# A change to a kernel

A Trainium2 kernel in raw Bass. Each change is traced through the code before it is run; then its result is given, and at the end why.

## The inputs

From the reference program:

~~~python
D_MODEL = 1024
BATCH = 1
SEQ = 256
DEPTH = 2
MIX_WIDTH = D_MODEL
N_MIXERS = 4
GROUP_WIDTH = MIX_WIDTH // N_MIXERS
N_GROUP_HEADS = 4
HEAD_DIM = GROUP_WIDTH // N_GROUP_HEADS
SHORT_CONV_WIDTH = 3
CHUNK = 128
IDX_HEADS = 4
IDX_DIM = 64
TOPK_MAX = 256
CONF_CONV_WIDTH = 31
Q_BLOCK = 128
ROPE_THETA = 10000.0
FFN_HIDDEN = -(-8 * D_MODEL // (3 * 256)) * 256
NORM_EPS = 1e-6
LN_EPS = 1e-5
NEG = -1e30
SPLIT_SIZES = (GROUP_WIDTH, GROUP_WIDTH, GROUP_WIDTH,
               GROUP_WIDTH, GROUP_WIDTH,
               GROUP_WIDTH, GROUP_WIDTH, GROUP_WIDTH,
               IDX_HEADS * IDX_DIM, IDX_DIM, IDX_HEADS,
               GROUP_WIDTH, GROUP_WIDTH)
IN_COLS = sum(SPLIT_SIZES)
DEPTH_2 = 1
GRID_W = 64
CTX_LEN = 256
D_MIX = D_MODEL
D_MLSTM = D_MIX // 2
MLSTM_HEADS = 4
MLSTM_DH = D_MLSTM // MLSTM_HEADS
QKV_BLOCK = 4
N_QKV_BLOCKS = D_MLSTM // QKV_BLOCK
CONV_K = 3
D_FOURIER = D_MIX - D_MLSTM
FOURIER_GROUPS = 4
D_IN_PROJ = 2 * D_MLSTM + D_FOURIER
def setup_inputs(seed=0):
    out = dict(first_inputs(seed))
    for name, value in second_inputs(seed + 1).items():
        if name != "x":
            out[name + "_2"] = value
    return out
def setup_inputs(seed=0):
    import zlib
    import numpy as np
    out = dict(_drawn_inputs(seed))
    spreads = {}
    factors = {'gmlp_ln_b': 3.81,
     'b_conf': 3.083,
     'g_post_ffn_2': 4.79,
     'mlstm_norm_w_2': 2.848,
     'b_router_group_2': 2.685,
     'b_router_expert_2': 5.661}
    for name, (base, spread) in spreads.items():
        noise = np.random.default_rng([zlib.crc32(name.encode()), seed]).standard_normal(out[name].shape)
        drawn = base * np.exp(spread * noise) if base else spread * noise
        out[name] = jnp.asarray(drawn.astype(out[name].dtype))
    for name, factor in factors.items():
        out[name] = (out[name] * factor).astype(out[name].dtype)
    return out
~~~

## The kernel

This version passes the check below. Parts that the changes do not touch are left out, as marked.

~~~python
from contextlib import ExitStack
import numpy as np
import concourse.bass as bass
from concourse import mybir
F32, F32R, I32 = mybir.dt.float32, mybir.dt.float32r, mybir.dt.int32
ALU = mybir.AluOpType
ACT = mybir.ActivationFunctionType
AX = mybir.AxisListType
P = 128
T = 256
NT = T // P
D = 1024
KD = D // P
DEPTH = 2
# ... lines 15 to 29 left out
DH = MW // MH
# ... lines 31 to 34 left out
QUAD = 4
OVER = QUAD
NPASS = NE + OVER
GRID_W, POS_BASE, ROPE_THETA = 64, 10000.0, 10000.0
# ... lines 39 to 49 left out
K_ID, K_COS, K_SIN = 0, P, P + 2 * HD
# ... lines 51 to 68 left out
N_SCRATCH = 13400
class Banks:
    def __init__(self):
        self.count, self.at = [0] * 8, {}
    def add(self, bank, *names, times=1):
        for name in names:
            self.at[name] = (bank, self.count[bank])
            self.count[bank] += times
# ... lines 77 to 92 left out
def second_banks():
# ... lines 94 to 101 left out
    for n in range(4):
        b.add(n, f"tl{n}")
# ... lines 104 to 131 left out
    for n in range(4):
        b.add(4 + n, f"t2{n}")
# ... lines 134 to 136 left out
    for n in range(4):
        b.add(4 + n, f"first{n}")
# ... lines 139 to 143 left out
    b.add(5, "eD1", times=2 * NPASS - 1)
    b.add(6, "e6", times=6 * NPASS // QUAD)
    b.add(7, "e7", times=10 * NPASS // QUAD)
# ... lines 147 to 161 left out
    def ready(self, eng, name, i=0):
        bank, n = self.index(name, i)
        eng.wait_ge(self.filled[bank], n + 1)
    def moved(self, ins, name):
        ins.then_inc(self.drained[self.plan.at[name][0]], 1)
    def arrived(self, eng, name, i=0):
        bank, n = self.index(name, i)
        eng.wait_ge(self.drained[bank], n + 2)
# ... lines 170 to 186 left out
def build(nc, a, out):
    ctx = ExitStack()
    with ctx:
# ... lines 190 to 213 left out
        rstd = sb("rstd", [P, 8])
        table_i = ctx.enter_context(nc.sbuf_tensor("table_i", [P, QUAD + 1], I32))
        half = sb("half", [P, 8])
        scratch = sb("scratch", [P, N_SCRATCH])
# ... lines 218 to 230 left out
        ident = const[:, K_ID:K_ID + P]
# ... lines 232 to 295 left out
        xn2 = again.take(NT, D)
# ... lines 297 to 306 left out
        t1, t2, t3, t4 = (again.take(NT) for _ in range(4))
# ... lines 308 to 328 left out
        ctx_x = Region(scratch, N_SCRATCH, ctx_at).take(NT, D)
# ... lines 330 to 352 left out
        gpost = [xn2[0:2, 1, :], scratch[0:2, 2 * BLOCK:2 * BLOCK + D]]
# ... lines 354 to 365 left out
        ada_in, before_ada = m_in + [sem("ada4_in"), sem("ada5_in")], (2 * DEPTH, 2 * DEPTH, DEPTH, DEPTH, 0, 0)
# ... lines 367 to 373 left out
        ss_ready, rstd_ready, xn_ready = sem("ss_ready"), sem("rstd_ready"), sem("xn_ready")
# ... lines 375 to 400 left out
        def layer_results(l):
            return Results(filled, drained, LAY, [l * n for n in LAY.count])
        M01, M23 = 32 * DEPTH + 32, 16 * DEPTH + 32
        sec = Results(filled, drained, SEC, [DEPTH * n for n in LAY.count])
        B1, B0 = NFB // 2, (NFB + 1) // 2
        @block.sync
        def _(sp):
# ... lines 408 to 410 left out
            with sp.Fori(0, DEPTH) as l:
# ... lines 412 to 428 left out
                sp.wait_ge(drained[3], l * LAY.count[3] + 1)
# ... lines 430 to 454 left out
            for s in range(ADA):
                if s == 4:
                    sp.wait_ge(block_used[1], B1 * DEPTH + 1)
                if s == 5:
                    sp.wait_ge(filled[3], DEPTH * LAY.count[3])
# ... lines 460 to 462 left out
            sp.wait_ge(drained[3], DEPTH * LAY.count[3] + 1)
            sp.dma_start(gfin, a["g_final"].partition_broadcast(P)).then_inc(pos_in, 16)
            for t in range(NT):
                sp.dma_start(ctx_x[:, t, :], a["ctx"][t * P:(t + 1) * P, :]).then_inc(ctx_in, 16)
# ... lines 467 to 484 left out
            def load(src, c, q, after=True):
                if after:
                    i, kind = divmod(c - 4, 3)
                    sec.ready(sp, ("eG", "eU", "eD1")[kind], 2 * (QUAD * q + i))
# ... lines 489 to 512 left out
        def _(pe):
            def chain(out_, pairs, first=True, last=True):
                for n, (lhsT, rhs) in enumerate(pairs):
                    ins = pe.matmul(out_, lhsT, rhs, start=first and n == 0, stop=last and n == len(pairs) - 1,
                                    skip_group_check=not (first and last))
                return ins
            def split_chain(out_, pairs, first=True, last=True):
                n = len(pairs)
                for i, ((xh, xl), (wh, wl)) in enumerate(pairs):
                    pe.matmul(out_, xh, wh, start=first and i == 0, stop=False, skip_group_check=True)
                    pe.matmul(out_, xh, wl, start=False, stop=False, skip_group_check=True)
                    ins = pe.matmul(out_, xl, wh, start=False, stop=last and i == n - 1, skip_group_check=True)
                return ins
            pe.wait_ge(const_in, 16)
            with pe.Fori(0, DEPTH) as l:
# ... lines 528 to 530 left out
                def transposes(name, ready):
                    for t in range(NT):
                        pe.wait_ge(xn_ready, ready + t)
                        for b in range(2):
                            job = f"{name}_{t}{b}"
                            res.room(pe, job)
                            for k in range(4):
                                c = (4 * b + k) * P
                                ins = pe.transpose(to(job)[:, k * P:(k + 1) * P], xn[:, t, c:c + P], ident)
# ... lines 540 to 578 left out
                for t in range(NT):
# ... lines 580 to 582 left out
                    for c in range(3):
                        ins = pe.transpose(to(job)[:, c * P:(c + 1) * P],
                                           ri[:, t, 2 * c:2 * c + 2, :].rearrange("p h d -> p (h d)"), ident)
# ... lines 586 to 605 left out
                for t in range(NT):
                    for g in range(2):
                        ins = pe.transpose(to("cvT")[:, t * T + g * P:t * T + (g + 1) * P],
                                           conv[:, g, t * P:(t + 1) * P], ident)
                res.done(ins, "cvT")
                for t in range(NT):
# ... lines 612 to 614 left out
                    for c in range(4):
                        ins = pe.transpose(to(job)[:, c * P:(c + 1) * P],
                                           rq[:, t, 2 * c:2 * c + 2, :].rearrange("p h d -> p (h d)"), ident)
# ... lines 618 to 637 left out
                def mixed_rows(job, part, t):
                    for k in range(2):
                        ins = pe.transpose(to(job)[:, k * T + t * P:k * T + (t + 1) * P],
                                           ycat[:, t, part, k * P:(k + 1) * P], ident)
# ... lines 642 to 649 left out
                for g in range(2):
                    for t in range(NT):
                        ins = pe.transpose(to("cnT")[:, g * T + t * P:g * T + (t + 1) * P],
                                           conv_n[:, t, g * P:(g + 1) * P], ident)
                res.done(ins, "cnT")
                def out_proj(ks, first, last):
                    for n in range(4):
                        t, c = n // 2, n % 2
                        if first:
# ... lines 659 to 664 left out
                        ins = split_chain(bank[n][:, :], pairs, first, last)
                        if last:
# ... lines 667 to 671 left out
                for job, t, u in (("pT0", 0, 0), ("pT1a", 1, 0), ("pT1b", 1, 1)):
                    pe.wait_ge(exp_ready, 8 * l + 4 * t + 4)
                    res.room(pe, job)
                    for h in range(H):
                        ins = pe.transpose(to(job)[:, h * P:(h + 1) * P], lg[t][:, h, u * P:(u + 1) * P], ident)
# ... lines 677 to 710 left out
                def down(slot, j, i, first=False, last=False):
# ... lines 712 to 714 left out
                    for n in range(4):
                        t, c = n // 2, n % 2
                        if first:
                            res.room(pe, f"y{n}")
                        o = GU + j * D + c * 512
                        ins = split_chain(bank[n][:, :], [((a2[:, 0, j, t * P:(t + 1) * P], a2[:, 1, j, t * P:(t + 1) * P]),
                                                           (fw_h[:, 1 - slot, o:o + 512], fw_l[:, slot, o:o + 512]))], first, last)
                        if last:
# ... lines 723 to 728 left out
                down(0, 0, 0, first=True)
# ... lines 730 to 740 left out
                down(0, 1, NFB - 1, last=True)
# ... lines 742 to 744 left out
            with pe.Fori(0, 2) as i:
                for s in range(ADA):
                    sec.room(pe, f"ada{s}", i)
                    wh, wl = (w.rearrange("p (k n) -> p k n", k=KD) for w in (ada_h[s % 2][:, :], ada_l[s]))
                    for j in (1, 2, 3, 0):
                        if j:
                            pe.wait_ge(ada_lo, 3 * (ADA * i + s) + j)
                        else:
                            pe.wait_ge(ada_first, ADA * i + s + 1)
                        ins = split_chain(bank[s][0:2, :], [((cs2[:, 0, k, :], cs2[:, 1, k, :]), (wh[:, k, :], wl[:, k, :]))
                                                            for k in (2 * j, 2 * j + 1)], j == 1, j == 0)
                    sec.done(ins, f"ada{s}")
            for s in range(ADA):
                sec.arrived(pe, f"ada{s}", 1)
            sec.room(pe, "modT")
            for n, row in enumerate((0, 1, 3, 4)):
                for k in range(KD):
                    ins = pe.transpose(to("modT")[:, 2 * (KD * n + k):2 * (KD * n + k) + 2],
                                       modrow[:, row * D + k * P:row * D + (k + 1) * P], ident[0:2, 0:2])
            sec.done(ins, "modT")
            def gate(q):
                pe.wait_ge(gate_rows, q + 1)
                for n in (2 * q, 2 * q + 1):
                    o = (2 + 3 * q) * D + (n % 2) * 512
# ... lines 769 to 775 stand in the diff
                        if t == 0:
                            sec.room(pe, f"{name}{n}")
# ... lines 778 to 791 stand in the diff
            pe.wait_ge(w2_first, 2)
            pe.wait_ge(w2_lo, 2)
            for q, (hh, hl) in enumerate(((hc_h, h_l), (h1_h, hl_l))):
                for j in range(MH):
                    at = slice(j * P, (j + 1) * P)
                    if q == 0:
                        sec.room(pe, f"xm{j}")
                    for n in range(4):
                        if j == 0:
                            pe.wait_ge(h2_ready, 4 * q + n + 1)
                        ins = split_chain(to(f"xm{j}")[:, q * T:(q + 1) * T],
                                          [((wh[:, k, at], wl[:, k, at]), (hh[:, k, :], hl[:, k, :])) for k in (2 * n, 2 * n + 1)],
                                          n == 0, n == 3)
                    if q == 1:
                        sec.done(ins, f"xm{j}")
            wh, wl = columns(1, z_h)
            pe.wait_ge(w2_lo, 6)
            for q in range(2):
                sec.room(pe, f"z{q}")
                for g in range(2):
                    at = slice((2 * q + g) * P, (2 * q + g + 1) * P)
                    ins = split_chain(to(f"z{q}")[:, g * T:(g + 1) * T],
                                      [((wh[:, k, at], wl[:, k, at]), (h1_h[:, k, :], hl_l[:, k, :])) for k in range(KD)])
                sec.done(ins, f"z{q}")
# ... lines 816 to 865 left out
            for c in range(4):
                pe.transpose(to("rT")[:, c * ROWS:(c + 1) * ROWS], rr[0:ROWS, c * P:(c + 1) * P], ident[0:ROWS, 0:ROWS])
            for t in range(NT):
                ins = pe.transpose(to("rT")[:, (4 + t) * ROWS:(5 + t) * ROWS], cum[0:ROWS, CTX + t * P:CTX + (t + 1) * P],
                                   ident[0:ROWS, 0:ROWS])
            sec.done(ins, "rT")
            def head_scores(h):
                sec.room(pe, f"rb{h}")
                for d in range(2):
                    r = 32 * d + h
                    ins = pe.matmul(to(f"rb{h}")[:, d * T:(d + 1) * T], ident[0:ROWS, r:r + 1].to_broadcast([ROWS, P]),
# ... lines 877 to 902 left out
            for n in range(2):
                pe.wait_ge(m_in[n], M01 + 32)
            def out_proj2(ks, first, last):
                for n in range(4):
                    t, c = n // 2, n % 2
                    if first:
                        sec.room(pe, f"wo{n}")
                    ins = chain(bank[n][:, :],
                                [(yT[:, k, t * P:(t + 1) * P],
                                  m[:, k // 4, (k % 4) * D + c * 512:(k % 4) * D + (c + 1) * 512]) for k in ks], first, last)
                    if last:
                        sec.done(ins, f"wo{n}")
            for p in range(2):
                sec.arrived(pe, f"fy{p}")
            out_proj2((4, 5, 6, 7), True, False)
            for p in range(2):
                pe.wait_ge(hn_ready, 1)
                sec.room(pe, f"hT{p}")
                for g in range(2):
                    for t in range(NT):
                        h = 2 * p + g
                        ins = pe.transpose(to(f"hT{p}")[:, g * T + t * P:g * T + (t + 1) * P],
                                           h_rows[:, t, h * DH:(h + 1) * DH], ident)
                sec.done(ins, f"hT{p}")
# ... lines 927 to 933 stand in the diff
            for t in range(NT):
                sec.room(pe, f"rt{t}")
                sec.done(chain(to(f"rt{t}")[:, 0:NG + NE], [(h_rt[:, k, t * P:(t + 1) * P], w_rt[:, k, :]) for k in range(KD)]),
                         f"rt{t}")
            pe.wait_ge(chosen_ready, 1)
            sec.room(pe, "rank")
            before, ones = const[:, K_BEFORE:K_BEFORE + P], const[:, K_ONES:K_ONES + P]
            chain(to("rank")[:, 0:NE], [(before, chosen[:, 0, :])])
            chain(to("rank")[:, NE:2 * NE], [(ones, chosen[:, 0, :]), (before, chosen[:, 1, :])])
            sec.done(chain(to("rank")[:, 2 * NE:3 * NE], [(ones, chosen[:, t, :]) for t in range(NT)]), "rank")
            def gather(bank_, side, c):
                for kk in range(2):
                    k = 2 * c + kk
                    pairs = [(xn_p[:, t, k * P:(k + 1) * P], choice[:, side, t, :]) for t in range(NT) for xn_p in (xn_h, xn_l)]
                    for n, (lhsT, rhs) in enumerate(pairs):
                        ins = pe.matmul(bank_[:, kk * T:(kk + 1) * T], lhsT, rhs, start=n == 0, stop=n == 3)
                return ins
            def transposed_choice(bank_, side, n, i):
                for t in range(NT):
# ... lines 953 to 960 stand in the diff
                    for part in range(2):
                        ins = pe.matmul(bank[n][:, :], choice_t[:, i, t * P:(t + 1) * P],
                                        y2[:, part, c * 512:(c + 1) * 512], start=first and part == 0,
                                        stop=last and part == 1, skip_group_check=True)
                    if last:
                        sec.done(ins, f"ye{n}")
            def expert_pass(q, i, final=False):
                p, side = QUAD * q + i, i // 2
                more = not (final and i >= 2)
                for kind, name in enumerate(("eG", "eU")):
                    pe.wait_ge(lo_ready, 12 * p + 4 * kind + 4)
                    if kind == 0 and i % 2 == 0:
                        pe.wait_ge(xg_ready, 4 * (2 * q + side) + 4)
                    sec.room(pe, name, 2 * p)
                    o = (3 * i + kind) % 4
                    wh, wl = (v.rearrange("p (k n) -> p k n", k=KD) for v in (w_h[:, kind, :], w_l[:, o, :]))
                    xs = [xg[:, side, part, :, (i % 2) * P:(i % 2 + 1) * P] for part in range(2)]
                    sec.done(split_chain(to(name)[:, :], [((xs[0][:, k, :], xs[1][:, k, :]), (wh[:, k, :], wl[:, k, :]))
                                                          for k in range(KD)]), name)
                if more:
                    if i % 2 == 0:
# ... lines 982 to 998 stand in the diff
                pe.wait_ge(lo_ready, 12 * p + 12)
                sec.arrived(pe, "e6", 6 * q + HIDDEN_T[i])
                o = (3 * i + 2) % 4
                for c, name in enumerate(("eD0", "eD1")):
                    sec.room(pe, name, 2 * p)
                    pairs = []
                    for j in range(4):
                        at = slice(j * D + c * 512, j * D + (c + 1) * 512)
                        pairs.append(((aT2[:, 0, j, :], aT2[:, 1, j, :]), (w_h[:, 2, at], w_l[:, o, at])))
                    sec.done(split_chain(to(name)[:, :], pairs), name)
                if more and i % 2:
                    for n, (name, at) in enumerate((("e6", 6 * q + CHOSEN_T6[i]), ("e7", 10 * q + CHOSEN_T7[i]))):
                        sec.room(pe, name, at)
                        sec.done(transposed_choice(to(name), 1 - side, n, (i + 1 + n) % QUAD), name)
            pe.wait_ge(choice_ready, 1)
            for c in range(4):
                sec.room(pe, f"first{c}")
                sec.done(gather(to(f"first{c}"), 0, c), f"first{c}")
            for n in range(2):
                sec.room(pe, f"first_sT{n}")
                sec.done(transposed_choice(to(f"first_sT{n}"), 0, n, n), f"first_sT{n}")
            pe.wait_ge(y_zero, 3)
            scatter(QUAD - 1, first=True)
# ... lines 1022 to 1025 left out
            with pe.If(pe.value_load(table_i[0:1, OVER:OVER + 1], min_val=0, max_val=OVER) > 0):
                for i in range(QUAD):
                    expert_pass(NE // QUAD, i, final=True)
                sec.arrived(pe, "eD1", 2 * NPASS - 2)
            sec.arrived(pe, "eD1", 2 * NE - 2)
            scatter(QUAD - 1, last=True)
        @block.scalar
        def _(act):
            act.wait_ge(x_in, 16 * NT)
            with act.Fori(0, DEPTH) as l:
# ... lines 1036 to 1038 left out
                def copy(job, dst, src, func=ACT.Copy, last=True):
                    ins = act.activation(dst, src, func)
                    if last:
# ... lines 1042 to 1046 left out
                def rounded_first(dst, src):
                    for n in range(4):
                        at = slice(n * 1024, (n + 1) * 1024)
                        act.activation(dst[:, at], src[:, at], ACT.Copy).then_inc(w1_hi, 1)
                def rounded_in(dst, src, subs):
                    for n in subs:
                        at = slice(n * 1024, (n + 1) * 1024)
                        act.activation(dst[:, at], src[:, at], ACT.Copy).then_inc(in_hi, 1)
                squares(lambda t: act.wait_ge(drained[2 * t + 1], l * LAY.count[2 * t + 1] + 1))
# ... lines 1056 to 1073 left out
                def vqi_copy(t):
                    res.ready(act, f"vqi{t}")
                    copy(None, zi[:, t, 0:256], to(f"vqi{t}")[:, 256:512], last=False)
# ... lines 1077 to 1132 left out
                for job, dst in (("pT0", pT0), ("pT1a", pT1[:, 0]), ("pT1b", pT1[:, 1])):
                    res.ready(act, job)
                    copy(job, dst, to(job)[:, :].rearrange("p (h q) -> p h q", h=H))
# ... lines 1136 to 1159 left out
            def copy(job, dst, src):
                sec.ready(act, job)
                sec.moved(act.activation(dst, src, ACT.Copy), job)
# ... lines 1163 to 1170 left out
            act.wait_ge(block_used[1], B1 * DEPTH + 1)
            for n in range(2 * ADA):
                if n == 1:
                    act.wait_ge(drained[3], DEPTH * LAY.count[3] + 1)
                    for t in range(NT):
                        act.activation(xn2[:, 0, :], x[:, t, :], ACT.Square, accum_out=ss[:, t:t + 1]).then_inc(ss_ready, 1)
                        act.wait_ge(ss_ready, 4 * DEPTH + t + 1)
# ... lines 1178 to 1182 left out
            for n, (src, o) in enumerate(((ctx_x, 2), (x, 0))):
                for t in range(NT):
                    act.activation(xn2[:, 0, :], src[:, t, :], ACT.Square, accum_out=ss[:, o + t:o + t + 1])\
                       .then_inc(ss_ready, 1)
                    act.wait_ge(ss_ready, 4 * DEPTH + 2 + 2 * n + t + 1)
            def rounded_columns(s, high):
                act.wait_ge(m_in[s], (M01, M01, M23)[s] + 16)
                for j in range(4):
                    at = slice(j * 1024, (j + 1) * 1024)
                    act.activation(high[:, at], m[:, s, at], ACT.Copy).then_inc(w2_hi, 1)
            sec.ready(act, "ada4", 1)
            rounded_columns(0, xm_h)
            def gate(q):
                for n in (2 * q, 2 * q + 1):
                    copy(f"gate{n}", gb[:, q, (n % 2) * 512:(n % 2 + 1) * 512], to(f"gate{n}")[:, :])
            gate(0)
            def modulated(name, dst, kind, row, high=None):
                def rounded_rows(n):
                    sec.arrived(act, f"{name}{n}")
                    act.activation(high[:, 2 * n:2 * n + 2, :], dst[:, 2 * n:2 * n + 2, :], ACT.Copy).then_inc(h2_rounded, 1)
                for n in range(4):
                    sec.ready(act, f"{name}{n}")
                    for k in range(2):
                        f = 2 * n + k
                        ins = act.activation(dst[:, f, :], to(f"{name}{n}")[:, k * T:(k + 1) * T], ACT.Identity,
# ... lines 1208 to 1213 stand in the diff
            act.wait_ge(mod_ready, 1)
            modulated("tc", hC, 0, 1, hc_h)
            gate(1)
            modulated("tl", hT, 0, 0, h1_h)
            sec.ready(act, "ada5", 1)
            rounded_columns(1, z_h)
            act.wait_ge(zeros_ready, 1)
            for j in range(MH):
                copy(f"xm{j}", xmp[:, j, :, 1:1 + CTX], to(f"xm{j}")[:, :].rearrange("p (s t) -> p s t", s=2))
            for q in range(2):
                sec.ready(act, f"z{q}")
                sec.moved(act.activation(szT[:, 2 * q:2 * q + 2, :], to(f"z{q}")[:, :].rearrange("p (g t) -> p g t", g=2),
                                         ACT.Silu), f"z{q}")
            for j in range(MH):
                act.wait_ge(pre_ready, j + 1)
                act.activation(actT[:, j, :].rearrange("p (s t) -> p s t", s=2), pre[:, j % 2], ACT.Silu,
                               bias=prm2[:, C2_CONVB + j:C2_CONVB + j + 1]).then_inc(act_ready, 1)
            for n in range(12):
                if n % 3 < 2:
                    copy(f"qkv{n}", qkvT[:, n % 3, n // 3, :], to(f"qkv{n}")[:, :])
            rounded_columns(2, u_h)
            sec.ready(act, "gates")
            act.activation(gi[0:ROWS, :], to("gates")[0:ROWS, :], ACT.Identity, bias=prm2[0:ROWS, C2_IG:C2_IG + 1])
            sec.moved(act.activation(gf[0:ROWS, :], to("gates")[64:64 + ROWS, :], ACT.Copy), "gates")
# ... lines 1238 to 1271 left out
            def result_squares(name):
                for n in range(4):
                    sec.ready(act, f"{name}{n}")
                    act.activation(xn2[:, n // 2, (n % 2) * 512:(n % 2 + 1) * 512], bank[n][:, :], ACT.Square,
                                   accum_out=ss[:, n:n + 1]).then_inc(ss_ready, 1)
            result_squares("wo")
            for t in range(NT):
                act.wait_ge(x_ready, 2 + t + 1)
                act.activation(xn2[:, t, :], x[:, t, :], ACT.Square, accum_out=ss[:, t:t + 1]).then_inc(ss_ready, 1)
            modulated("t2", h_rt, 2, 0)
# ... lines 1282 to 1311 left out
            def expert_pass(q, i, final=False):
# ... lines 1313 to 1319 left out
                sec.ready(act, "e6", 6 * q + HIDDEN_T[i])
                act.activation(aT2[:, 0].rearrange("p j s -> p (j s)"), to("e6")[:, :], ACT.Copy).then_inc(hidden_rounded, 1)
                up = not (final and i == QUAD - 1)
                for c in range(2):
                    if c and up:
                        rounded(q, 3 * i + 4, (0,))
                    if more:
                        tokens = "e7", 1 - side, 2 * (i % 2) + c, 2 * p + 4 + c, 10 * q + PIECES[i][c]
# ... lines 1328 to 1330 left out
                for c, name in enumerate(("eD0", "eD1")):
# ... lines 1332 to 1336 left out
                if more and i % 2:
                    for n, name in enumerate(("e6", "e7")):
                        choices(name, (i + 1 + n) % QUAD, p + 1 + n)
            for c in range(4):
                gathered(f"first{c}", 0, c, c, 0)
                rounded_tokens(f"first{c}", 0, c, c, 0)
# ... lines 1343 to 1354 left out
        def _(dve):
            dve.memset(half[:, :], -0.5).then_inc(half_ready, 1)
            dve.wait_ge(const_in, 16)
            with dve.Fori(0, DEPTH) as l:
# ... lines 1359 to 1364 left out
                def norm(n):
                    for t in range(NT):
                        dve.wait_ge(rstd_ready, 4 * l + 2 * n + t + 1)
                        dve.tensor_scalar(xn[:, t, :], x[:, t, :], rstd[:, t:t + 1], None, ALU.mult).then_inc(xn_ready, 1)
                def gained_piece(name, gain, dst, n):
# ... lines 1370 to 1373 left out
                    res.moved(dve.tensor_tensor(dst[:, 4 * b:4 * b + 4, t * P:(t + 1) * P],
# ... lines 1375 to 1453 left out
                for r in range(TOPK // 8):
# ... lines 1455 to 1473 left out
                    if r == 6:
                        dve.wait_ge(norm_rstd, 2 * l + 1)
                        for t in range(NT):
                            dve.tensor_scalar(zg[:, t, G:2 * G], zg[:, t, G:2 * G], bnag[:, t, 0:1], rstd[:, 2 + t:3 + t],
# ... lines 1478 to 1508 left out
                for t in range(NT):
                    ins = dve.tensor_scalar(conv_n[:, t, :], to("cvT")[:, t * T:(t + 1) * T], bnag[:, 2 + t, 0:1],
                                            rstd[:, 4 + t:5 + t], ALU.subtract, ALU.mult)
# ... lines 1512 to 1568 left out
                    if n:
                        rest_of_h(n - 1)
                rest_of_h(3)
                rest_of_block(0, 0, range(4, 6))
                def ffn_hidden(j, i):
                    dve.wait_ge(silu_ready, 2 * NFB * l + 2 * i + j + 1)
                    dve.tensor_tensor(sga[:, j, :], sga[:, j, :], to(f"gu{j}")[:, T:2 * T], ALU.mult).then_inc(a_step, 1)
                    dve.wait_ge(a_step, 4 * (NFB * l + i) + 2 * j + 1)
                    dve.tensor_copy(a2[:, 0, j, :], sga[:, j, :]).then_inc(a_step, 1)
                    dve.wait_ge(a_step, 4 * (NFB * l + i) + 2 * j + 2)
                    res.moved(dve.tensor_tensor(a2[:, 1, j, :], sga[:, j, :], f32(a2[:, 0, j, :]), ALU.subtract), f"gu{j}")
                with dve.Fori(0, B1) as r:
                    for s in range(2):
                        ffn_hidden(0, 2 * r + s)
                        rest_of_block(1 - s, 2 * r + s + 1, range(0, 4))
                        ffn_hidden(1, 2 * r + s)
                        rest_of_block(1 - s, 2 * r + s + 1, range(4, 6))
                for j in range(2):
                    ffn_hidden(j, NFB - 1)
                add_to_x("y")
                assert S.n == DVE_STEPS, S.n
            S = Steps(dve, dve_step, DEPTH * DVE_STEPS)
            def to(job):
                return bank[SEC.at[job][0]]
# ... lines 1593 to 1602 stand in the diff
            dve.tensor_tensor(cs2[:, 1], cs, f32(cs2[:, 0]), ALU.subtract).then_inc(cs_ready, 1)
            def rest_of_chunk(i, s):
                for j in range(1, 4):
                    at = slice(j * 1024, (j + 1) * 1024)
                    dve.wait_ge(ada_hi, 4 * (ADA * i + s) + j + 1)
                    dve.tensor_tensor(ada_l[s][:, at], ada_w[s][:, at], f32(ada_h[s % 2][:, at]), ALU.subtract).then_inc(ada_lo, 1)
            def add_rows(i, s):
                sec.ready(dve, f"ada{s}", i)
                part = modrow[:, (ADA * i + s) * 512:(ADA * i + s + 1) * 512]
                sec.moved(dve.tensor_tensor(part, part, bank[s][0:2, :], ALU.add), f"ada{s}")
            rest_of_chunk(0, 0)
            dve.wait_ge(rows_in, 16)
            for n in range(2 * ADA):
                if n + 1 < 2 * ADA:
                    rest_of_chunk((n + 1) // ADA, (n + 1) % ADA)
                if n == 3:
                    dve.wait_ge(drained[3], DEPTH * LAY.count[3] + 1)
                    dve.wait_ge(pos_in, 32)
                    dve.wait_ge(rstd_ready, 4 * DEPTH + 2)
                    for t in range(NT):
                        S.then(dve.scalar_tensor_tensor(x[:, t, :], x[:, t, :], rstd[:, t:t + 1], gfin, ALU.mult, ALU.mult))
                        dve.tensor_tensor(x[:, t, :], x[:, t, :], pos[:, t, :], ALU.add).then_inc(x_ready, 1)
                add_rows(n // ADA, n % ADA)
            for s in range(ADA):
                sec.arrived(dve, f"ada{s}", 1)
            dve.wait_ge(gains_in, 32)
            for q in range(2):
                part = modrow[:, (2 + 3 * q) * D:(3 + 3 * q) * D]
                dve.tensor_tensor(part, part, gpost[q], ALU.mult).then_inc(gate_rows, 1)
            copy("modT", modc.rearrange("p n k r -> p (n k r)"), to("modT")[:, 0:64])
            sec.arrived(dve, "modT")
            for kind, gain in ((1, C2_PREMIX), (3, C2_PREFFN)):
                S.then(dve.tensor_scalar(modc[:, kind], modc[:, kind], 1.0, None, ALU.add))
                ins = dve.tensor_tensor(modc[:, kind], modc[:, kind],
                                        prm2[:, gain:gain + KD].unsqueeze(2).to_broadcast([P, KD, 2]), ALU.mult)
# ... lines 1638 to 1645 stand in the diff
                    dve.wait_ge(w2_hi, 4 * s + j + 1)
                    dve.tensor_tensor(w_l[:, s, at], m[:, s, at], f32(high[:, at]), ALU.subtract).then_inc(w2_lo, 1)
            def rest_of_rows(q, dst, src, high):
                for n in range(4):
                    part = (slice(None), slice(2 * n, 2 * n + 2), slice(None))
# ... lines 1651 to 1658 stand in the diff
            for j in range(MH):
                sec.arrived(dve, f"xm{j}")
                if j >= 2:
                    dve.wait_ge(act_ready, j - 1)
                for w in range(3):
                    c, shifted = prm2[:, C2_CONV + 4 * w + j:C2_CONV + 4 * w + j + 1], xmp[:, j, :, w:w + CTX]
                    if w == 0:
                        S.then(dve.tensor_scalar(pre[:, j % 2], shifted, c, None, ALU.mult))
                    else:
                        ins = dve.scalar_tensor_tensor(pre[:, j % 2], shifted, c, pre[:, j % 2], ALU.mult, ALU.add)
                        if w == 1:
                            S.then(ins)
                ins.then_inc(pre_ready, 1)
            dve.wait_ge(zeros_ready, 2)
            for c in range(4):
                copy(f"vt{c}", vtok[:, c, :, 0:DH], to(f"vt{c}")[:, :].rearrange("p (h d) -> p h d", h=MH))
            for j in range(MH):
                n = 3 * j + 2
                copy(f"qkv{n}", qkvT[:, 2, j, :], to(f"qkv{n}")[:, :])
            rest_of_columns(2, u_h)
            sec.arrived(dve, "gates")
            S.then(dve.tensor_scalar(gf[0:ROWS, :], gf[0:ROWS, :], prm2[0:ROWS, C2_FG:C2_FG + 1], None, ALU.add))
            dve.scalar_tensor_tensor(gx[0:ROWS, :], gf[0:ROWS, :], -1.0, gf[0:ROWS, :], ALU.mult, ALU.min).then_inc(f_abs, 1)
            dve.wait_ge(f_log, 2)
            S.then(dve.scalar_tensor_tensor(gf[0:ROWS, :], gf[0:ROWS, :], 0.0, gx[0:ROWS, :], ALU.min, ALU.subtract))
            def scan(dst, src, op, start):
                S.did(dve.tensor_tensor_scan(dst[0:MH, :], src[0:MH, :], src[0:MH, :], start, op, ALU.bypass))
                b = slice(32, 32 + MH)
                S.then(dve.tensor_tensor_scan(dst[b, CTX - 1::-1], src[b, CTX - 1::-1], src[b, CTX - 1::-1], start, op, ALU.bypass))
                S.then(dve.tensor_tensor_scan(dst[b, S2 - 1:CTX - 1:-1], src[b, S2 - 1:CTX - 1:-1], src[b, S2 - 1:CTX - 1:-1],
                                              dst[b, 0:1], op, ALU.bypass))
# ... lines 1690 to 1707 left out
            def combine(h):
                for d in range(2):
# ... lines 1710 to 1715 left out
                    for t in range(NT):
                        dst = h_rows[:, t, h * DH:(h + 1) * DH]
                        if d == 0:
                            ins = dve.tensor_scalar(dst, o[:, t, 0:DH], rq2[:, t:t + 1], None, ALU.mult)
                        else:
                            ins = dve.scalar_tensor_tensor(dst, o[:, t, 0:DH], rq2[:, t:t + 1], dst, ALU.mult, ALU.add)
# ... lines 1722 to 1735 left out
            for n in range(8):
                t, h = n // MH, n % MH
                part = h_rows[:, t, h * DH:(h + 1) * DH]
                ins = dve.tensor_scalar(part, part, bag[:, n, 0:1], rstd[:, n:n + 1], ALU.subtract, ALU.mult)
            ins.then_inc(hn_ready, 1)
            for h in range(MH):
                sec.arrived(dve, f"hT{h // 2}")
                S.then(dve.scalar_tensor_tensor(hm[:, h, :], actT[:, h, CTX:S2], prm2[:, C2_SKIP + h:C2_SKIP + h + 1], hm[:, h, :],
                                                ALU.mult, ALU.add))
                dve.tensor_tensor(yT[:, h, :], hm[:, h, :], szT[:, h, :], ALU.mult).then_inc(y_ready, 1)
            def gated_add(name, count, q, done):
                halves = [slice(c * 512, (c + 1) * 512) for c in range(2)]
                for t in range(NT):
                    dve.wait_ge(rstd_ready, 4 * DEPTH + count + t + 1)
                    for c in range(2):
                        n = 2 * t + c
                        sec.moved(dve.scalar_tensor_tensor(tmp[:, n, :], bank[n][:, :], rstd[:, t:t + 1], gb[:, q, halves[c]],
                                                           ALU.mult, ALU.mult), f"{name}{n}")
                    for c in range(2):
                        n = 2 * t + c
                        sec.arrived(dve, f"{name}{n}")
                        ins = dve.tensor_tensor(x[:, t, halves[c]], x[:, t, halves[c]], tmp[:, n, :], ALU.add)
                        if done is out_ready or c:
                            ins.then_inc(done, 1)
            def rest_of_piece(q, c, subs=range(4)):
                for j in subs:
                    at = slice(j * 1024, (j + 1) * 1024)
# ... lines 1763 to 1769 stand in the diff
                S.did(dve.tensor_tensor(xn_l[:, t, :], xn2[:, t, :], f32(xn_h[:, t, :]), ALU.subtract))
            for i in range(QUAD):
                S.did(dve.tensor_copy(pick_w[:, i, 2:2 + P], ident))
            rest_of_piece(0, 0)
            dve.wait_ge(router_in, 32)
            for t in range(NT):
                sec.ready(dve, f"rt{t}")
                ins = dve.tensor_tensor(logit[:, t, :], to(f"rt{t}")[:, 0:NG + NE], b_rt, ALU.add)
                sec.moved(ins, f"rt{t}")
            for t in range(NT):
                sec.arrived(dve, f"rt{t}")
            def over(v, n):
                return v.unsqueeze(2).to_broadcast([P, NT, n])
            def first_max(dst, best, src, n):
                rank = const[:, K_RANK + NE - n:K_RANK + NE].unsqueeze(1).to_broadcast([P, NT, n])
                S.then(dve.tensor_reduce(best, src, AX.X, ALU.max))
                S.then(dve.tensor_tensor(dst, src, over(best, n), ALU.is_equal))
                S.then(dve.tensor_tensor(dst, dst, rank, ALU.mult))
                S.then(dve.tensor_reduce(t4, dst, AX.X, ALU.max))
                S.then(dve.tensor_tensor(dst, dst, over(t4, n), ALU.is_equal))
            first_max(gsel, t1, logit[:, :, 0:NG], NG)
            dve.tensor_tensor(gd, logit[:, :, 0:NG], over(t1, NG), ALU.subtract).then_inc(g_diff, 1)
            el = expert_l[:, :, 0:NE]
# ... lines 1793 to 1804 left out
            first_max(p2, t2, el, NE)
            dve.tensor_tensor(chosen, p1, p2, ALU.add).then_inc(chosen_ready, 1)
            dve.tensor_tensor(t3, t2, t1, ALU.subtract).then_inc(e_diff, 1)
# ... lines 1808 to 1812 left out
            S.then(dve.tensor_scalar(t2, t3, 1.0, None, ALU.add))
            S.then(dve.reciprocal(t2, t2))
            S.then(dve.tensor_tensor(t1, t1, t2, ALU.mult))
            S.then(dve.tensor_tensor(t2, t3, t1, ALU.mult))
            dve.wait_ge(chosen_ready, 1)
            S.then(dve.tensor_tensor(p1, p1, over(t1, NE), ALU.mult))
            S.then(dve.tensor_tensor(p2, p2, over(t2, NE), ALU.mult))
# ... lines 1820 to 1844 left out
            def expert_pass(q, i, final=False):
# ... lines 1846 to 1863 left out
                sec.moved(dve.tensor_tensor(aT2[:, 1].rearrange("p j s -> p (j s)"), to("e6")[:, :],
                                            f32(aT2[:, 0].rearrange("p j s -> p (j s)")), ALU.subtract), "e6")
# ... lines 1866 to 1871 left out
                for c, name in enumerate(("eD0", "eD1")):
                    if c:
                        ahead_of(4, 2)
                        if more and i % 2:
                            for n, (bank_, at) in enumerate((("e6", 6 * q + CHOSEN_T6[i]), ("e7", 10 * q + CHOSEN_T7[i]))):
# ... lines 1877 to 1918 left out
        def _(pool):
# ... lines 1920 to 1924 left out
            def root(S, dst, src, n, scale, eps, ready):
                v = ms[:, dst:dst + n]
# ... lines 1927 to 1931 left out
                pool.tensor_tensor(rstd[:, dst:dst + n], v, half[:, 0:n], ALU.pow).then_inc(ready, 1)
            def row_roots(S, count, o=0):
                for t in range(NT):
                    pool.wait_ge(ss_ready, count + t + 1)
                    root(S, o + t, ss[:, o + t:o + t + 1], 1, 1.0 / D, EPS, rstd_ready)
            with pool.Fori(0, DEPTH) as l:
                res = layer_results(l)
                S = Steps(pool, pool_step, l * POOL_STEPS)
                def rest_of(hi, count, dst, src, high, subs, done):
                    for i, n in enumerate(subs):
                        at = slice(n * 1024, (n + 1) * 1024)
                        pool.wait_ge(hi, count + i + 1)
                        settle(pool, passed)
                        pool.tensor_tensor(dst[:, at], src[:, at], f32(high[:, at]), ALU.subtract).then_inc(done, 1)
# ... lines 1946 to 1992 left out
            S = Steps(pool, pool_step, DEPTH * POOL_STEPS)
            N = 4 * DEPTH
# ... lines 1995 to 2031 left out
            def result_root(count):
                for t in range(NT):
                    pool.wait_ge(ss_ready, N + count + 2 * t + 2)
                    S.then(pool.tensor_tensor(ms[:, 6 + t:7 + t], ss[:, 2 * t:2 * t + 1], ss[:, 2 * t + 1:2 * t + 2], ALU.add))
                    root(S, t, ms[:, 6 + t:7 + t], 1, 1.0 / D, EPS, rstd_ready)
# ... lines 2037 to 2044 left out
def constants():
# ... lines 2046 to 2067 left out
    rows = T // GRID_W
    pos = np.concatenate([np.repeat(table(rows), GRID_W, 0), np.tile(table(GRID_W), (rows, 1))], -1)
# ... lines 2070 to 2076 left out
def layouts(i):
# ... lines 2078 to 2083 left out
    a["prm"] = np.stack([np.concatenate([
        columns(i["g_mix"][l], i["g_ffn"][l], i["w_conv_a"][l], i["w_conf"][l], i["b_conf"][l], i["conf_ln_g"][l],
                i["conf_ln_b"][l]), i["b_s"][l].T], 1) for l in range(DEPTH)])
    a["gmlp_ln"] = np.concatenate([i["gmlp_ln_g"], i["gmlp_ln_b"]], 1)
    a["w_s"] = i["w_s"].transpose(0, 3, 1, 2).reshape(DEPTH, P, H * P)
# ... lines 2089 to 2092 left out
    a["ffn"] = np.concatenate([in_blocks(i["w_gate"], FB), in_blocks(i["w_up"], FB),
                               by_partition(i["w_down"].reshape(DEPTH, NFB, FB, D))], 3)
# ... lines 2095 to 2122 left out
def kernel(**inputs):
# ... lines 2124 to 2130 left out
    return run_bass_kernel_spmd(nc, [arrays], core_ids=[0]).results[0]["out"].reshape(1, T, D)
~~~

## The check

Each version is built for the chip and then run in the instruction-level simulator with its race detector on. The run must end, and the outputs must be finite and agree with the reference within bounds. A version can fail by a data race, a semaphore race, a deadlock, NaN or inf, wrong values, a read of memory that it has not written, or a refusal by the build. The simulator fills memory that was never written with NaN and refuses most reads of bytes that still belong to an earlier tile.

## Change 1, to the kernel above

~~~diff
--- before.py
+++ after.py
@@ -769,7 +769,7 @@
                     sec.room(pe, f"gate{n}")
                     sec.done(pe.matmul(bank[n][:, :], ident[0:2, 0:1].to_broadcast([2, P]), modrow[:, o:o + 512],
                                        start=True, stop=True), f"gate{n}")
-            def transposes2(name, ready):
+            def transposes2(name, ready, rows):
                 for t in range(NT):
                     pe.wait_ge(xn_ready, ready + t)
                     for n in range(4):
@@ -778,14 +778,14 @@
                         for k in range(2):
                             c = (2 * n + k) * P
                             ins = pe.transpose(to(f"{name}{n}")[:, k * T + t * P:k * T + (t + 1) * P],
-                                               xn2[:, t, c:c + P], ident)
+                                               rows[:, t, c:c + P], ident)
                         if t == NT - 1:
                             sec.done(ins, f"{name}{n}")
             XN = 4 * DEPTH
             gate(0)
-            transposes2("tc", XN + 1)
+            transposes2("tc", XN + 1, ctx_x)
             gate(1)
-            transposes2("tl", XN + 3)
+            transposes2("tl", XN + 3, xn2)
             def columns(s, high):
                 return (w.rearrange("p (k n) -> p k n", k=KD) for w in (high, w_l[:, s, :]))
             wh, wl = columns(0, xm_h)
@@ -927,7 +927,7 @@
             for h in range(0, MH, 2):
                 pe.wait_ge(y_ready, h + 2)
                 out_proj2((h, h + 1), False, h + 2 == MH)
-            transposes2("t2", XN + 5)
+            transposes2("t2", XN + 5, xn2)
             for n in range(4):
                 sec.arrived(pe, f"t2{n}")
             pe.wait_ge(router_in, 32)
@@ -953,8 +953,8 @@
                     ins = pe.matmul(bank_[:, t * (P + 2):(t + 1) * (P + 2)], choice[:, side, t, n * P:(n + 1) * P],
                                     pick_w[:, i, 2 - 2 * t:P + 4 - 2 * t], start=True, stop=True)
                 return ins
-            def scatter(i, first=False, last=False):
-                for n in range(4):
+            def scatter(i, results=range(4), first=False, last=False):
+                for n in results:
                     t, c = n // 2, n % 2
                     if first:
                         sec.room(pe, f"ye{n}")
@@ -982,17 +982,18 @@
                         pe.wait_ge(choice_ready, 2 * q + side + 2)
                     sec.room(pe, "e7", 10 * q + PIECES[i][0])
                     sec.done(gather(to("e7"), 1 - side, 2 * (i % 2)), "e7")
+                sec.arrived(pe, "eD1", 2 * p - 2)
+                if i in (1, 3):
+                    sec.arrived(pe, "e6", 6 * q - 1 + 3 * (i // 2))
+                else:
+                    sec.arrived(pe, "e7", 10 * q - 6 + 5 * (i // 2))
+                scatter((i - 1) % QUAD, (0, 1))
                 sec.arrived(pe, "eU", 2 * p)
                 sec.room(pe, "e6", 6 * q + HIDDEN_T[i])
                 for j in range(4):
                     ins = pe.transpose(to("e6")[:, j * P:(j + 1) * P], hidden[:, j * P:(j + 1) * P], ident)
                 sec.done(ins, "e6")
-                sec.arrived(pe, "eD1", 2 * p - 2)
-                if i in (1, 3):
-                    sec.arrived(pe, "e6", 6 * q - 1 + 3 * (i // 2))
-                else:
-                    sec.arrived(pe, "e7", 10 * q - 6 + 5 * (i // 2))
-                scatter((i - 1) % QUAD)
+                scatter((i - 1) % QUAD, (2, 3))
                 if more:
                     sec.room(pe, "e7", 10 * q + PIECES[i][1])
                     sec.done(gather(to("e7"), 1 - side, 2 * (i % 2) + 1), "e7")
@@ -1208,6 +1209,8 @@
                                              scale=modc[:, kind + 1, f, row:row + 1], bias=modc[:, kind, f, row:row + 1])
                     sec.moved(ins, f"{name}{n}")
                     if high is not None and n:
+                        if n == 1:
+                            sec.ready(act, f"{name}3")
                         rounded_rows(n - 1)
                 if high is not None:
                     rounded_rows(3)
@@ -1593,10 +1596,10 @@
             def copy(job, dst, src):
                 sec.ready(dve, job)
                 sec.moved(dve.tensor_copy(dst, src), job)
-            def normed(count, src, o):
+            def normed(count, src, dst, o):
                 for t in range(NT):
                     dve.wait_ge(rstd_ready, 4 * DEPTH + count + t + 1)
-                    dve.tensor_scalar(xn2[:, t, :], src[:, t, :], rstd[:, o + t:o + t + 1], None, ALU.mult).then_inc(xn_ready, 1)
+                    dve.tensor_scalar(dst[:, t, :], src[:, t, :], rstd[:, o + t:o + t + 1], None, ALU.mult).then_inc(xn_ready, 1)
             dve.wait_ge(silu_c, 1)
             dve.tensor_copy(cs2[:, 0], cs).then_inc(cs_ready, 1)
             dve.wait_ge(cs_ready, 1)
@@ -1638,8 +1641,9 @@
                 if kind == 1:
                     S.then(ins)
             ins.then_inc(mod_ready, 1)
+            normed(2, ctx_x, ctx_x, 2)
             dve.wait_ge(rstd_ready, 4 * DEPTH + 6)
-            normed(2, ctx_x, 2)
+            normed(4, x, xn2, 0)
             def rest_of_columns(s, high, subs=range(4)):
                 for j in subs:
                     at = slice(j * 1024, (j + 1) * 1024)
@@ -1651,8 +1655,6 @@
                     dve.wait_ge(h2_rounded, 4 * q + n + 1)
                     dve.tensor_tensor(dst[part], src[part], f32(high[part]), ALU.subtract).then_inc(h2_ready, 1)
             rest_of_columns(0, xm_h, (2, 3))
-            sec.ready(dve, "tc3")
-            normed(4, x, 0)
             rest_of_rows(0, h_l, hC, hc_h)
             rest_of_rows(1, hl_l, hT, h1_h)
             rest_of_columns(1, z_h)
@@ -1763,7 +1765,7 @@
                     dve.wait_ge(hi_ready, 48 * q + 4 * c + j + 1)
                     dve.tensor_tensor(w_l[:, c % 4, at], m[:, c % 4, at], f32(w_h[:, c % 3, at]), ALU.subtract).then_inc(lo_ready, 1)
             gated_add("wo", 6, 0, x_ready)
-            normed(8, x, 0)
+            normed(8, x, xn2, 0)
             for t in range(NT):
                 dve.wait_ge(xn_ready, 4 * DEPTH + 4 + t + 1)
                 S.then(dve.tensor_copy(xn_h[:, t, :], xn2[:, t, :]))
~~~

### Trace

1. The diff, in its order.
- `transposes2` takes `rows`. tc reads `ctx_x`; tl and t2 read `xn2`.
- `scatter` takes `results=range(4)` and touches banks 0-3 (ye), `choice_t` and `y2`.
- In the PE `expert_pass`, the waits on eD1 and e6/e7 and half of the scatter move ahead of the hidden transposes. Results 2 and 3 keep the place after them.
- ACT `modulated` with `high` gains `sec.ready(act, f"{name}3")` at n == 1.
- DVE `normed` takes `dst`. The context rows are normalised in place, the wait for `4 * DEPTH + 6` moves after them, and the x rows go to `xn2` at once, without `sec.ready(dve, "tc3")`.
- The later `normed(8, x, xn2, 0)` is only respelled.

2. Call forms. `scatter(QUAD - 1, first=True)` and `scatter(QUAD - 1, last=True)` use keywords, so the inserted positional parameter does not shift them. All three `normed` calls and all three `transposes2` calls have the new arity.

3. In-place context norm. ACT reads `ctx_x[:, t]` in its Square with `ss_ready` on completion; pool waits `ss_ready`, forms the root and increments `rstd_ready`. With DEPTH = 2, N = 8. The final norm brings `rstd_ready` to 10, the context roots to 11 and 12, the x roots to 13 and 14. `normed(2, ctx_x, ctx_x, 2)` waits 8+2+0+1 = 11, then 12, and uses rstd columns 2 and 3. Each overwrite follows the Square that read the raw row. An SBUF to SBUF `tensor_scalar` with identical input and output patterns has exact, not partial, overlap; the Trainium skill's VectorE page warns only of partial overlap.

4. Does dropping the earlier wait for 14 endanger `xn2`? All four Squares dump into `xn2[:, 0, :]`. The context norm no longer writes there. `normed(4, x, xn2, 0)` stands after `dve.wait_ge(rstd_ready, 4 * DEPTH + 6)` = 14, which follows all four Squares. `gpost[0]` is `xn2[0:2, 1, :]`; it is read by DVE in the gate row products, which precede the norm on the same queue, with DVE's own wait `sec.arrived(dve, "modT")` on its later modT copy between them, and once wrote ahead of the old norm too. The wait for 14 also sits behind a `ctx_x` norm and the modc steps. Closed.

5. May the x norm skip tc3? The removed wait protected `xn2` from the tc transposes. tc now reads `ctx_x`, so no PE read of `xn2` is pending. `xn_ready` goes 9, 10 for context and 11, 12 for x. PE waits XN+1 = 9, 10 for tc, 11, 12 for tl, 13, 14 for t2. DVE alone increments, in one order, so the same increments meet each threshold even when DVE runs ahead. The later DVE wait `4 * DEPTH + 4 + t + 1` = 13, 14 still matches.

6. Operands. `ctx_x` is cut from `scratch`, the same kind of region as the F32 buffers, with shape (NT, D) like `xn2`. `rows[:, t, c:c + P]` is [128, 128] with the same `ident`. PE writes PSUM from SBUF. Legal.

7. Could the new ACT wait deadlock? For tc: ACT has passed `gate(0)`, then waits `mod_ready`, drains tc0 and tc1, and waits for tc3 to be filled. PE fills tc in t order, each n in its own job, and takes every room at t == 0. tc3's room needs only jobs planned before tc on that bank, drained by DVE or by ACT already. `xn_ready` 10 comes from DVE without a wait on ACT's modulated work. PE's `gate(1)` comes after tc, so it does not stand in front. For tl: ACT has finished `gate(1)`, and PE needs `xn_ready` 12, which DVE reaches before its first `h2_rounded` wait. tl3 is filled without anything ACT still owes. The same threshold is waited again at n == 3, harmlessly. Closed.

8. Does the longer life of `ctx_x` meet a new writer? PE now reads it until tc3 is filled. After the DVE norm, the printed candidates include ACT's `hC` and `hc_h`, DVE's `h_l` and the `w_l` pieces of `rest_of_columns(0, xm_h, (2, 3))`. `hc_h` is first written in `rounded_rows(0)`, after the new ready on tc3. `h_l` is written after `h2_rounded`, which follows that. `xm_h` is issued before `gate(0)`, ahead of the modulation, and is not moved.

9. `hC` at n = 0 is written once tc0 is filled, while PE may be reading `ctx_x` for tc1 to tc3 at t = 1. The guard stands after the `hC` writes of n = 0 and n = 1. This is a race only if `hC` shares `ctx_at`'s bytes; likewise for `w_l[:, 0]` pieces 2 and 3. `ctx_at` and these regions' places are left out, and so are the pool steps in that span. The placement of the guard fits an overlap with `hc_h` alone; no printed line shows an overlap with `hC` or `w_l`.

10. Scatter, y2 side. PE's `sec.room(pe, "eU", 2p)` is on bank 5 shared with eD1, whose index runs 2p for pass p. `sec.arrived(pe, "eD1", 2 * p - 2)` asks for the previous pass's eD1 to be drained, which the eU room already required. So y2 of pass p-1 is complete before the early scatter. y2 is next overwritten after eD of pass p is filled; PE issues that after both halves, and the Trainium skill's TensorE page says matmuls start and complete in program order. Closed.

11. Scatter, choice side. e6 has 6 jobs a quad: h0, h1, c1, h2, h3, c3. i = 1 waits 6q-1, the c3 of the quad before (slot 0, from (3+1+0)%4); the scatter uses slot 0. i = 3 waits 6q+2, c1, slot 2; the scatter uses slot 2. e7 has 10: i = 0 waits 10q-6, the earlier quad's c1 on e7, slot 3; i = 2 waits 10q-1, slot 1. All match `(i - 1) % QUAD`. For q = 0 the negative offsets name jobs issued before the expert passes, with the same thresholds as before.

12. Can those waits, now ahead of the hidden transposes, stall? Each names a job issued in an earlier pass. ACT drains the e6/e7 jobs in `choices` at the end of that pass, so no consumer needs e6 of pass p first. In the final pass `more` is false only for i ≥ 2; i = 3 waits c1, issued at i = 1 where `more` holds. No cycle.

13. Accumulation. Results 0, 1 then 2, 3 cover t = 0 and t = 1 with c = 0, 1 exactly once per slot. Banks 0-3 stay apart from e6 on bank 6, so the `start=True` of the hidden transposes clears no bits of an open ye group. `sec.arrived(pe, "eU", 2 * p)` still stands before the transposes that read `hidden`.

14. Weighing. Counts, thresholds, banks and operands all close, and the scatter split keeps every producer wait in front of its reads. The riskiest new access is PE's read of `ctx_x` during tc. Against `hc_h` it is closed by `sec.ready(act, f"{name}3")`; against `hC` or other hidden neighbours the layout lines are left out, leaving a data race as the residual risk. The forecast is a pass.

Verdict before the run: it passes the check (chance of passing: 80 in 100).

### Result

The version passed the check.

## Why change 1 passed

A near version failed with a data race:

~~~text
RaceCondition: Single-core race (core 0)
WRITE(scratch) without proper synchronization with prior op WRITE(scratch) which is Activation instruction #397, but this WRITE is only synchronized with Activation instructions through #396.
Prior Instruction I-4414 : ACT Activation wait:S[ss_ready]>=13 out=[dt.float32@scratch_set+8208:[[13400, 128], [1, 1024]], dt.float32@ss_set+1:[[4, 128], [1, 1]]] in=[dt.float32@x_set+1024:[[2048, 128], [1, 1024]], 0, 1, 0] func=ActivationFunctionType.Square  update:S[ss_ready]++1
[cut]
~~~

From that version to this one:

~~~diff
--- before.py
+++ after.py
@@ -1643,4 +1643,5 @@
             ins.then_inc(mod_ready, 1)
             normed(2, ctx_x, ctx_x, 2)
+            dve.wait_ge(rstd_ready, 4 * DEPTH + 6)
             normed(4, x, xn2, 0)
             def rest_of_columns(s, high, subs=range(4)):
~~~

It most easily breaks at `xn2[:, 0, :]`. ACT uses that row as the output of every row Square there, two for `ctx_x` and two for `x`, while DVE's `normed(4, x, xn2, 0)` writes its first normalised row there. Inside `normed`, the t = 0 wait is 8+4+0+1 = 13. That proves only that the root of x row 0 exists; the Square of x row 1 may still be writing. The line `dve.wait_ge(rstd_ready, 4 * DEPTH + 6)` asks for 14, a root that pool forms only after that last Square's `ss_ready` increment.

The near version lacks exactly this line. Its message names the Activation Square with `S[ss_ready]>=13`, input `x_set+1024` (x row 1), output in `scratch` and `ss_set+1`, and says the later write is synchronised only through Activation #396, not #397. The second writer is not named; it is likely the DVE norm of row 0. The rule, from the message and the code: a wait on row 0's root does not cover row 1's Square when both use one dump row.

The context norm needs no such wait, because it now writes `ctx_x`, each row after its own Square. Dropping `sec.ready(dve, "tc3")` holds because tc now reads `ctx_x`. ACT's wait on tc3 precedes the first `hc_h` rounding.

On a chip. No chip run of this version is shown, and a pass in the simulator leaves that open.

The trace in hindsight. The forecast was right. Step 4 decided it: it puts the wait for 14 after all four Squares and before the `xn2` write, which is the near version's missing line. Step 14 ranked the `ctx_x` read as riskier and left that wait unnamed.

Step 4 also says the gate products "once wrote ahead of the old norm too". They write `modrow` and only read `gpost[0]`.

Steps 8 and 9 rested on unseen layout. The pass settles the `hC` and `w_l` doubt for the checker only. Step 10's bank for eU and its `y2` overwrite, step 11's order of jobs in e6 and e7, and step 12's draining by `choices` rest on left-out lines. Step 11's offsets and slots 0, 2, 3 and 1 recount correctly from the printed formulas.

To carry over. When a normalisation is moved earlier and writes a row that another engine's Squares also use as a dump, check that the wait before the first write covers the last Square into that row, not just the Square for the row being normalised.
